# A change to a kernel

A Trainium2 kernel in raw Bass. Each change is traced through the code before it is run; then its result is given, and at the end why.

## The inputs

From the reference program:

~~~python
D_MODEL = 1024
BATCH = 1
SEQ = 512
DEPTH = 2
DEC_BATCH = 1
DEC_SEQ = 256
PAST_LEN = 128
GRID_W = 64
N_BRANCH = 3
BRANCH_WIDTH = D_MODEL // 2
ROPE_THETA = 10000.0
EPS = 1e-6
NEG = -1e30
A_QK_DIM = 64
A_V_DIM = 2 * A_QK_DIM
A_HEADS = BRANCH_WIDTH // A_V_DIM
A_QK_WIDTH = 2 * A_HEADS * A_QK_DIM
Q_BLOCK = 128
B_HEAD_DIM = 64
B_HEADS = BRANCH_WIDTH // B_HEAD_DIM
NA_KH = 8
NA_KW = 16
C_GROUPS = ((128, 1), (512, 4), (2048, 16))
C_HEAD_DIM = 128
C_HEADS_PER_GROUP = BRANCH_WIDTH // C_HEAD_DIM
C_HEADS = len(C_GROUPS) * C_HEADS_PER_GROUP
C_QKV_WIDTH = C_HEADS * C_HEAD_DIM
C_QBLOCK = 64
COL_A_Q = 0
COL_A_K = COL_A_Q + A_QK_WIDTH
COL_A_V = COL_A_K + A_QK_WIDTH
COL_B_Q = COL_A_V + BRANCH_WIDTH
COL_B_K = COL_B_Q + BRANCH_WIDTH
COL_B_V = COL_B_K + BRANCH_WIDTH
COL_C_Q = COL_B_V + BRANCH_WIDTH
COL_C_K = COL_C_Q + C_QKV_WIDTH
COL_C_V = COL_C_K + C_QKV_WIDTH
COL_Z = COL_C_V + C_QKV_WIDTH
COL_G = COL_Z + N_BRANCH * BRANCH_WIDTH
def setup_inputs(seed: int = 0) -> dict:
    key = jax.random.key(seed)
    ks = jax.random.split(key, 22)
    f32 = jnp.float32
    def nrm(k, shape, s):
        return jax.random.normal(k, shape, f32) * s
    def gain(k, shape):
        return 1.0 + 0.02 * jax.random.normal(k, shape, f32)
    return {
        'x_prompt': nrm(ks[0], (BATCH, SEQ, D_MODEL), 1.0),
        'x_sample': nrm(ks[1], (DEC_BATCH, DEC_SEQ, D_MODEL), 1.0),
        'c_prompt': nrm(ks[2], (BATCH, D_MODEL), 1.0),
        'c_sample': nrm(ks[3], (DEC_BATCH, D_MODEL), 1.0),
        'ln_g': gain(ks[4], (DEPTH, D_MODEL)),
        'w_ada': nrm(ks[5], (DEPTH, D_MODEL, 3 * D_MODEL), D_MODEL ** -0.5),
        'b_ada': nrm(ks[6], (DEPTH, 3 * D_MODEL), 0.02),
        'w_in': nrm(ks[7], (DEPTH, D_MODEL, IN_WIDTH), D_MODEL ** -0.5),
        'qn_a': gain(ks[8], (DEPTH, A_QK_DIM)),
        'kn_a': gain(ks[9], (DEPTH, A_QK_DIM)),
        'lam_q1': nrm(ks[10], (DEPTH, A_QK_DIM), 0.1),
        'lam_k1': nrm(ks[11], (DEPTH, A_QK_DIM), 0.1),
        'lam_q2': nrm(ks[12], (DEPTH, A_QK_DIM), 0.1),
        'lam_k2': nrm(ks[13], (DEPTH, A_QK_DIM), 0.1),
        'subln_a': gain(ks[14], (DEPTH, A_V_DIM)),
        'qn_b': gain(ks[15], (DEPTH, B_HEAD_DIM)),
        'kn_b': gain(ks[16], (DEPTH, B_HEAD_DIM)),
        'rpb_b': nrm(ks[17], (DEPTH, B_HEADS, 2 * NA_KH - 1, 2 * NA_KW - 1), 0.1),
        'qn_c': gain(ks[18], (DEPTH, C_HEAD_DIM)),
        'kn_c': gain(ks[19], (DEPTH, C_HEAD_DIM)),
        'w_br': nrm(ks[20], (DEPTH, N_BRANCH, BRANCH_WIDTH, D_MODEL), BRANCH_WIDTH ** -0.5),
        'w_out': nrm(ks[21], (DEPTH, D_MODEL, D_MODEL), D_MODEL ** -0.5),
    }
def setup_inputs(seed=0):
    import zlib
    import numpy as np
    out = dict(_drawn_inputs(seed))
    spreads = {}
    factors = {'ln_g': 6.128,
     'qn_a': 8.0,
     'kn_a': 8.0,
     'lam_q1': 8.0,
     'lam_k1': 8.0,
     'lam_q2': 16.746,
     'lam_k2': 4.44,
     'subln_a': 8.0,
     'qn_b': 8.0,
     'kn_b': 8.0,
     'rpb_b': 8.0,
     'qn_c': 8.0,
     'kn_c': 8.0}
    for name, (base, spread) in spreads.items():
        noise = np.random.default_rng([zlib.crc32(name.encode()), seed]).standard_normal(out[name].shape)
        drawn = base * np.exp(spread * noise) if base else spread * noise
        out[name] = __import__('jax').numpy.asarray(drawn.astype(out[name].dtype))
    for name, factor in factors.items():
        out[name] = (out[name] * factor).astype(out[name].dtype)
    return out
~~~

## The kernel

This version passes the check below. Parts that the changes do not touch are left out, as marked.

~~~python
from contextlib import ExitStack
import math
import numpy as np
import concourse.bass as bass
from concourse import mybir
F32 = mybir.dt.float32
F32R = mybir.dt.float32r
BF16 = mybir.dt.bfloat16
U16 = mybir.dt.uint16
ALU = mybir.AluOpType
ACT = mybir.ActivationFunctionType
AX = mybir.AxisListType
P = 128
D = 1024
DEPTH = 2
SEQ, DEC = 512, 256
TOK = SEQ + DEC
KC = D // P
BW = D // 2
HK = BW // P
# ... lines 21 to 25 left out
LOWEST = -3.0e38
GROUPS = ((0, SEQ // P, SEQ), (SEQ // P, DEC // P, DEC))
COLS = ((0, SEQ), (SEQ, DEC))
HEADS = 4
# ... lines 30 to 49 left out
def layer_units(l):
    out, ada = [], [("a", l, e) for e in range(ADA_GROUPS[l])]
    def head(kind, h, g=0, middle=False):
# ... lines 53 to 64 left out
    for h in range(1, HEADS):
        head("B", h, middle=True)
    for h in range(HEADS):
        for g in range(3):
            head("C", h, g)
            if (h, g) == (0, 1):
                gates_and_merge("B")
# ... lines 72 to 77 left out
UNITS = [u for units in LAYER_UNITS for u in units]
AT = {u: n for n, u in enumerate(UNITS)}
def joint(u):
    return u[0] == "q" and u[2:5] == ("A", 0, 0) and u[5] < JOINT
def bank_key(u):
    return ("score" if joint(u) and u[5] >= 2 else "proj", AT[u] % 2)
BEFORE_IN_BANK, _banks = {}, {}
for _u in UNITS:
    BEFORE_IN_BANK[_u] = _banks.get(bank_key(_u))
    _banks[bank_key(_u)] = _u
MOVES = {("B", 3, 0, 4): range(0, 4), ("B", 3, 0, 5): range(4, 7), ("C", 0, 0, 0): range(7, KC + 1)}
# ... lines 89 to 92 left out
def opened(u):
    if u[0] == "q":
        _, l, kind, h, g, t = u
        if g == 0 and kind in "AB" and h > 0:
            return (l, kind, h - 1, t)
        if g == 0 and kind in "BC" and h == 0:
            return (l, "A" if kind == "B" else "B", 3, t)
# ... lines 100 to 103 left out
    if u[0] == "a":
        n = AT[u] - AT[("q", u[1], "C", 3, 2, 5)]
# ... lines 106 to 108 left out
OPENED = [opened(u) for u in UNITS]
ATT = [a for a in OPENED if a is not None]
AT_TILE = {a: n for n, a in enumerate(OPENED)}
ATT_AT = {a: n for n, a in enumerate(ATT)}
assert len(ATT) == len(set(ATT)) == DEPTH * 3 * HEADS * TILES
def narrow(a):
# ... lines 115 to 120 stand in the diff
        if n >= 3 and OPENED[n - 3] is not None and by_rows(OPENED[n - 3]):
            out.append(("y", OPENED[n - 3]))
        if n >= 2 and UNITS[n - 2][0] in "qa":
            out.append(("t", UNITS[n - 2]))
    return out
# ... lines 126 to 128 left out
TURNED_BEFORE = {e: next((b for b in reversed(TURNED[:n]) if turned_in_narrow(b) == turned_in_narrow(e)), None)
                 for n, e in enumerate(TURNED)}
def pieces_of(u):
# ... lines 132 to 135 left out
    return [({"g": "m", "b": "m"}.get(u[0], u[0]), *u[1:-1], u[-1] // 2)]
FIRST_USE, LAST_USE = {}, {}
for _n, _u in enumerate(UNITS):
    for _p in pieces_of(_u):
        FIRST_USE.setdefault(_p, _n)
# ... lines 141 to 148 left out
STORED = {p: n for n, p in enumerate(p for p in PIECES if p[0] != "a")}
FIRST_PIECES = [[p for p in PIECES if p[:4] == ("q", l, "A", 0)] for l in range(DEPTH)]
BY_NORM = [p for pieces in FIRST_PIECES for p in pieces]
def split_slots():
    out, before = {}, 0
    for n, p in enumerate(PIECES):
        if p in BY_NORM:
            continue
        if p[0] == "a":
            continue
        free = LAST_USE[BEFORE_IN_SLOT[p]] if BEFORE_IN_SLOT[p] else -1
        before = max(before + 1, FIRST_USE[p] - 3 if p[:1] + p[2:4] == ("q", "A", 1) else min(free + 3, FIRST_USE[p] - 3))
# ... lines 161 to 173 left out
    def at(self, event):
        return self.sem, self.value[event]
    def inc(self, event):
        assert self.order[self.told] == event, (self.order[self.told], event)
        self.told += 1
        return self.sem, self.unit
def build(nc, x_in, c_in, w, w_mod, w_first, rows, cols, ada_first, rpb, ident_in, sum_in, rope_a, rope_c, mask_c, mask_s, mask_b, lam_c, y):
    ctx = ExitStack()
    with ctx:
# ... lines 183 to 204 left out
        y_t = sb("y_t", [P, HK, TOK], F32, t_at["yz_lo"])
# ... lines 206 to 220 left out
        bias = [sb(f"bias{b}", [P, 2, 256], F32, slot2 + 4 * (2 * (256 + 160) + 512 * b)) for b in range(4)]
        assert 2 * (256 + 160) + 2048 <= 3 * TOK + 9 * P
        probs = [sb(f"probs{b}", [P, 1024]) for b in range(2)]
# ... lines 224 to 227 left out
        probs_t = sb("probs_t", [P, 768])
# ... lines 229 to 238 left out
        ident = sb("ident", [P, P])
# ... lines 240 to 278 left out
        ps_score = pt("ps_score", 2)
        ps_pt = pt("ps_pt", 2)
        ps_pv = pt("ps_pv", 1)
# ... lines 282 to 346 left out
        act_read = tally("act_read", [u for u in UNITS if u[0] in "qazg"])
# ... lines 348 to 359 left out
        score_ready = tally("score_ready", ATT)
# ... lines 361 to 365 left out
        mix_ready = tally("mix_ready", [a for a in ATT if a[1] == "A"])
        weight_ready = tally("weight_ready", [a for a in ATT if not narrow(a)])
        bias_ready = tally("bias_ready", bias_parts)
        pt_ready = tally("pt_ready", ATT)
        pt_act = tally("pt_act", ATT)
        v_moved = tally("v_moved", [(l, h, t) for l in layers for h in range(HEADS) for t in range(4)], unit=16 * 5)
        pv_ready = tally("pv_ready", ATT)
        y_sq = tally("y_sq", [a for a in ATT if a[1] == "A"])
        y_ln = tally("y_ln", [a for a in ATT if a[1] == "A"])
        y_rstd = tally("y_rstd", [a for a in ATT if a[1] == "A"])
        y_ready = tally("y_ready", [a for a in ATT if by_rows(a)])
        y_out = tally("y_out", [a for a in ATT if not by_rows(a)])
# ... lines 378 to 397 left out
        def move_views(a, spare, n):
            src = a[:, n, 0:SEQ].rearrange("p (x r k) -> p r k x", r=4, k=8) if n < KC else spare
            dst = spare if n == 0 else a[:, n - 1, 0:SEQ]
            return (dst if n == KC else dst.rearrange("p (r k x) -> p r k x", r=4, k=8)), src
        def out_part(k, part):
            return out_early[k][part][:] if k < len(out_early) else (act_hi, act_lo)[part][:, k, :]
        def bank_of(u):
            return (AT[u] % 2) * 512
        def made(u, c0, c1):
            bank = bank_of(u)
            return (ps_proj if bank_key(u)[0] == "proj" else ps_score)[:, bank + c0:bank + c1]
        def tile_of(kind, h, g, part, t):
            if kind == "C" and g == 2:
                return own_v[:, t % 5, :] if part == 2 else own_qk[:, t % 2, part, :]
            b = 2 if kind == "C" and g == 1 else h % 2
            return qkv[b][:, part, t * P:(t + 1) * P]
        def keys_of(kind, t):
# ... lines 415 to 420 stand in the diff
            return 0 if t < 3 else t - 2
        def blocks(kind, t):
            g0, n, keys = GROUPS[group_of(t)]
            if kind == "A":
                return [(b * P, 0, g0 + b, slice(0, P)) for b in range(n)]
            if kind == "B":
                tiles = near_blocks(t) if t < 4 else (4, 5)
                return [(m * 512 + b * P, 0, vt, slice(64 * m, 64 * m + 64))
                        for m in range(2) for b, vt in enumerate(tiles)]
            return ([(b * P, 0, g0 + b, slice(0, P)) for b in range(2)]
                    + [(256 + (g - 1) * P, g, t, slice(0, P)) for g in (1, 2)])
        def near(n):
            first = AT[LAYER_UNITS[UNITS[n][1]][0]]
            back = [n - i if n - i >= first else None for i in range(4)]
            return (*(None if i is None else OPENED[i] for i in back),
                    *(None if i is None else UNITS[i] for i in back[1:]))
        block = ctx.enter_context(nc.Block())
        @block.sync
        def _(sp):
            rel_base = RPB_ALL - (RPB_PAD + 7 * 31 + 15)
            def load_biases(l, h):
                if h == 0:
                    sp.wait_ge(*xn_ready.at((l, 1, KC - 1)))
                else:
                    sp.wait_ge(*bias_ready.at((l, h - 1, 3)))
                for m in range(2):
                    src = rpb[l, 2 * h + m]
                    sp.dma_start(rel_p[:, m, :], bass.AP(src.tensor, src.offset + (rel_base + 8 - RP),
                                                         [[1, 16], [31, 8], [1, RP]])).then_inc(rel_p_in.sem, 16)
                for m in range(2):
                    src = rpb[l, 2 * h + m]
                    for j in range(2):
                        sp.dma_start(rel_s[64 * j:64 * j + 64, m, :],
                                     bass.AP(src.tensor, src.offset + (rel_base + 2 + j - RS),
                                             [[31, 4], [4, 16], [1, RS]])).then_inc(rel_s_in.sem, 16)
            def move_values(l, h, t):
                sp.wait_ge(*act_read.at(("q", l, "C", h, 0, t)))
                dst = qkv[h % 2]
                for j, s, n in ((0, 112, 16), (0, 0, 16), (1, 16, 32), (2, 48, 32), (3, 80, 32)):
                    at = 32 * t + (s + 16) % P % 32
                    sp.dma_start(dst[at:at + n, 2, j * P:(j + 1) * P], v_new[s:s + n, t, :]).then_inc(v_moved.sem, 16)
            def load_first(k):
                if first_slots[k] in first_slots[:k]:
                    sp.wait_ge(*first_done.at(first_slots.index(first_slots[k])))
                sp.dma_start(first_ada[k][:], w_first[k]).then_inc(first_in[k], 16)
            for k in range(KC):
                sp.dma_start(merged[:, k, :], x_in[:, k, :]).then_inc(x_loaded[k], 16)
            for dst, src in ((ada_b, ada_first), (sums, sum_in)):
                sp.dma_start(dst[:], src).then_inc(first_small_in, 16)
            sp.dma_start(col[:], cols[0]).then_inc(*col_in.inc(0))
            load_first(0)
            for p in PIECES:
                b = SLOT_OF[p]
                if p == PIECES[1]:
                    load_first(1)
                    sp.dma_start(row_lam[:], rows[0, 768:1024].partition_broadcast(P)).then_inc(*lam_in.inc(0))
                    sp.dma_start(row[:], rows[0, 0:768].partition_broadcast(P)).then_inc(*row_in.inc(0))
                    load_first(2)
                if p == PIECES[2]:
                    for k in range(3, KC - 2):
                        load_first(k)
                    for dst, src in ((ident, ident_in), (cos_a, rope_a)):
                        sp.dma_start(dst[:], src).then_inc(consts_in, 16)
                    for k in range(KC - 2, KC):
                        load_first(k)
                if p in PIECES[2:4]:
                    sp.wait_ge(*first_done.at(b - 2))
                if p == PIECES[4]:
                    for dst, src in ((mb_bits, mask_b), (cos_c, rope_c), (mc_bits, mask_c), (ms_bits, mask_s)):
                        sp.dma_start(dst[:], src).then_inc(later_in, 16)
                if p[0] == "q" and p[5] == 0:
                    if p[2] == "B" and p[3] > 1:
                        load_biases(p[1], p[3] - 1)
                    if p[2:5] == ("C", 0, 0):
                        load_biases(p[1], HEADS - 1)
# ... lines 496 to 499 left out
                if before:
                    sp.wait_ge(*proj_ready.at(UNITS[LAST_USE[BEFORE_IN_SLOT[p]]]))
                if p[0] == "a":
                    sp.dma_start(w_ada[b][:], w_mod[sum(ADA_GROUPS[:p[1]]) + p[2]]).then_inc(*w_in[b].inc(p))
                else:
                    sp.dma_start(w_raw[b][:, 0:WIDTH[p[0]]], w[STORED[p], :, 0:WIDTH[p[0]]]).then_inc(*w_in[b].inc(p))
# ... lines 506 to 508 left out
        def _(pool):
# ... lines 510 to 512 left out
            def biases(l, h):
                for part, last in enumerate((2, 3, 4, 5)):
# ... lines 515 to 518 left out
                    if h > 0:
                        pool.wait_ge(*masked.at((l, "B", h - 1, last)))
# ... lines 521 to 542 left out
        def _(pe):
# ... lines 544 to 550 left out
            def claim(u):
                before = BEFORE_IN_BANK[u]
                if bank_key(u)[0] == "score" and u[1] > 0:
                    pe.wait_ge(*ntop_ready.at((u[1] - 1, "C", HEADS - 1, TILES - 1)))
# ... lines 555 to 565 left out
            def first_columns(k):
# ... lines 567 to 569 left out
                columns_of(ps_pv, k % 2 * 256, 256, first_ada[k]).then_inc(*first_done.inc(k))
# ... lines 571 to 576 left out
            def joint_tiles(l):
                units = LAYER_UNITS[l][:JOINT]
                slots = [SLOT_OF[p] for p in pieces_of(units[0])]
                def one(u, k):
                    t, b = u[5], slots[k // 4]
                    for n, (s, m) in enumerate(((0, 0), (0, 1), (1, 0))):
# ... lines 583 to 586 left out
                def ready(k):
                    if (l, k) == (0, 0):
                        pe.wait_ge(begin_lo_ready, 1)
                    elif k == 4 or k == (1 if l == 0 else 0):
# ... lines 591 to 620 left out
            def mean_squares(l, half):
                c0, n = COLS[half]
                pe.wait_ge(*sq_added.at((l, last_square(l, half))))
                pe.matmul(ps_pt[:, half * 512:half * 512 + n], ones[:], sq_sum[:, c0:c0 + n], start=True, stop=True
                          ).then_inc(*ms_ready.inc((l, half)))
            def scores(a):
                l, kind, h, t = a
                g0, n, _ = GROUPS[group_of(t)]
                keys = keys_of(kind, t)
                last = ("q", l, kind, h, 2, t) if kind == "C" else ("q", l, kind, h, 0, g0 + n - 1)
# ... lines 631 to 637 stand in the diff
                    v = qkv[h % 2][:, 1, :]
                    for g in range(3):
                        c0, m = (0, keys) if g == 0 else (keys + (g - 1) * P, P)
                        for i in range(4):
                            k = tile_of("C", h, g, 1, t)
                            if g == 0:
                                k = bass.AP(v.tensor, v.offset + 32 * i,
                                            [v.ap[0], [32 * ((i + 1) % 4 - i), 2], [P, 4], [1, 32]])
                            op = pe.matmul(ps_score[32 * i:32 * i + 32, c0:c0 + m],
                                           tile_of("C", h, g, 0, t)[:, 32 * i:32 * i + 32], k, start=True, stop=True)
                elif kind == "C":
                    for g in range(3):
                        lo, m = (0, keys) if g == 0 else (keys + (g - 1) * P, P)
                        kk = qkv[h % 2][:, 1, g0 * P:g0 * P + keys] if g == 0 else tile_of("C", h, g, 1, t)
                        op = pe.matmul(ps_score[:, lo:lo + m], tile_of("C", h, g, 0, t), kk, start=True, stop=True)
                else:
                    for m in range(2):
                        rows_ = slice(64 * m, 64 * m + 64)
                        q, k = qkv[h % 2][rows_, 0, t * P:(t + 1) * P], qkv[h % 2][rows_, 1, g0 * P:g0 * P + keys]
                        if kind == "B" and t < 4:
# ... lines 658 to 677 stand in the diff
                if narrow(a):
                    pe.wait_ge(*v_moved.at((l, h, 3)))
                    for n in range(4):
                        _, g, vt, vc = blk[n]
                        for i in range(4):
                            op = pe.matmul(ps_pv[32 * i:32 * i + 32, 0:P],
                                           probs_t[:, n * P + 32 * i:n * P + 32 * i + 32],
                                           tile_of(kind, h, g, 2, (i + n) % 4 if n < 2 else vt),
                                           start=n == 0, stop=n == 3)
                    op.then_inc(*pv_ready.inc(a))
                    return
                if kind == "B":
                    for n in range(2):
# ... lines 691 to 698 stand in the diff
                        sta, mov = (pt, v) if kind == "A" else (v, pt)
                        op = pe.matmul(ps_pv[:, 0:P], sta, mov, start=n == 0, stop=n == len(blk) - 1)
                op.then_inc(*pv_ready.inc(a))
            def turn_y(a):
# ... lines 703 to 705 left out
                pe.transpose(turned_y(a), y_tok[:], ident[:]).then_inc(*turned_t.inc(("y", a)))
            def turn_unit(u):
                if TURNED_BEFORE[("t", u)]:
                    pe.wait_ge(*turned_out.at(TURNED_BEFORE[("t", u)]))
                if u[0] == "q":
                    pe.wait_ge(*qk_ready.at(u))
                    pe.transpose(ps_tr[:, 0:P], qk[:, 0:P], ident[:])
                    op = pe.transpose(ps_tr[:, P:2 * P], qk[:, P:2 * P], ident[:])
# ... lines 714 to 724 left out
            for n, u in enumerate(UNITS):
                l = u[1]
                a0, a1, a2, a3, u1, u2, u3 = near(n)
                at = n - AT[LAYER_UNITS[l][0]]
                if joint(u):
                    if u[5] == 0:
                        joint_tiles(l)
                    continue
                def between(k):
                    for after, t in late_turns.get(at, ()):
# ... lines 735 to 750 stand in the diff
                        pe.wait_ge(*hi_moved.at((l, k + 2)))
                        pe.wait_ge(*lo_moved.at((l, k + 2)))
                    if u == ("q", l, "A", 0, 0, JOINT) and k < KC - 1:
                        pe.wait_ge(*lo_ready.at((l, 1, k + 1)))
# ... lines 755 to 761 left out
                if u[0] == "q":
                    _, _, kind, h, g, t = u
# ... lines 764 to 772 left out
                elif u[0] == "a":
# ... lines 774 to 805 left out
        def _(act):
# ... lines 807 to 811 left out
            def high_part(p):
                b, n, c0 = SLOT_OF[p], WIDTH[p[0]], 0
                act.wait_ge(*w_in[b].at(p))
                if p == PIECES[0]:
                    c0 = 384
                    act.activation(w_hi[b][:, 0:c0], w_raw[b][:, 0:c0], ACT.Copy).then_inc(begin_hi_ready, 1)
                act.activation(w_hi[b][:, c0:n], w_raw[b][:, c0:n], ACT.Copy).then_inc(*w_hi_ready.inc(p))
            def squares(l, n):
# ... lines 820 to 823 left out
                dst = sq_sum[:, c0:c0 + m] if n < 2 else sq_new[n % 3][:, 0:m]
                act.activation(dst, merged[:, f, c0:c0 + m], ACT.Square).then_inc(*sq_all.inc((l, n)))
# ... lines 826 to 828 left out
            def copy_first(k):
# ... lines 830 to 832 left out
                act.activation(first_row[:, k % 2, :], ps_pv[:, k % 2 * 256:k % 2 * 256 + 256],
                               ACT.Copy).then_inc(*first_copied.inc(k))
            def roots(l, half):
                c0, n = COLS[half]
                act.wait_ge(*ms_ready.at((l, half)))
                act.activation(rstd_all[:, c0:c0 + n], ps_pt[:, c0:c0 + n], ACT.Ln,
                               bias=eps[:], scale=1.0 / D).then_inc(*ln_all.inc((l, half)))
# ... lines 840 to 842 left out
            def normed_high(l, half, k):
# ... lines 844 to 846 left out
                act.activation(act_hi[:, at, c0:c0 + n], normed[:, at, c0:c0 + n], ACT.Identity,
                               bias=mod[:, k, half:half + 1]).then_inc(*hi_ready.inc((l, half, k)))
# ... lines 849 to 876 left out
            def move_high(l, n):
                act.wait_ge(*proj_ready.at(("q", l, "B", 3, 0, 3)))
                if n > 0:
                    act.wait_ge(*hi_moved.at((l, n - 1)))
                dst, src = move_views(act_hi, yz_hi[:, 0, 0:SEQ], n)
                act.activation(dst, src, ACT.Copy).then_inc(*hi_moved.inc((l, n)))
            def turn_out(u):
                act.wait_ge(*turned_t.at(("t", u)))
                if u[0] == "q":
                    _, _, kind, h, g, t = u
                    if kind == "C" and g == 2:
                        dst = own_qk[:, t % 2, :, :]
                    else:
                        dst = qkv[2 if kind == "C" and g == 1 else h % 2][:, 0:2, t * P:(t + 1) * P]
                    if kind == "C" and g == 0 and t < 4:
                        v = qkv[h % 2][:, 0, t * P:(t + 1) * P]
                        src = ps_tr[:, 0:256].rearrange("p (a b) -> p a b", a=2)
                        act.activation(bass.AP(v.tensor, v.offset, [v.ap[0], [TOK + 16, 2], [1, 112]]), src[:, :, 0:112],
                                       ACT.Copy)
                        act.activation(bass.AP(v.tensor, v.offset + 112, [v.ap[0], [TOK - 112, 2], [1, 16]]),
                                       src[:, :, 112:P], ACT.Copy).then_inc(*turned_out.inc(("t", u)))
                        return
                    if kind == "B" and t < 4:
# ... lines 900 to 902 left out
                        act.activation(bass.AP(v.tensor, v.offset + first, [v.ap[0], [step, 2], [1, 64]]),
                                       ps_tr[:, 0:P].rearrange("p (g j) -> p g j", g=2), ACT.Copy)
                        act.activation(dst[:, 1, :], ps_tr[:, P:2 * P], ACT.Copy).then_inc(*turned_out.inc(("t", u)))
                        return
                    act.activation(dst, ps_tr[:, 0:256].rearrange("p (a b) -> p a b", a=2),
                                   ACT.Copy).then_inc(*turned_out.inc(("t", u)))
                else:
                    if u[2] >= 2:
                        act.wait_ge(*mod_summed.at((*u[:2], u[2] - 2)))
                    act.activation(mod_new[:, u[2] % 2, :], ps_tr[:, 0:6], ACT.Copy).then_inc(*turned_out.inc(("t", u)))
            def turn_out_y(a):
                l, kind, h, t = a
                act.wait_ge(*turned_t.at(("y", a)))
                act.activation(y_t[:, h, t * P:(t + 1) * P], turned_y(a), ACT.Copy,
# ... lines 917 to 932 stand in the diff
                if u[0] == "q":
                    _, _, kind, h, g, t = u
                    if heads_first(u):
                        segs = SEGS[kind]
                        d = 256 // segs
                        if items.index(u) >= 2:
                            act.wait_ge(*newton_step.at((items[items.index(u) - 2], 2)))
                        for s in range(segs):
                            op = act.activation(square[:, s * d:(s + 1) * d], made(u, s * d, (s + 1) * d), ACT.Square,
                                                accum_out=squares_of(u)[:, s:s + 1])
                        op.then_inc(*sq_ready.inc(u))
                    else:
                        act.activation(square[:], made(u, 0, 256), ACT.Square).then_inc(*sq_ready.inc(u))
                    dst = v_new[:, t, :] if kind == "C" and g == 0 and t < 4 else tile_of(kind, h, g, 2, t)
                    act.activation(dst, made(u, 256, 384), ACT.Copy).then_inc(*act_read.inc(u))
                elif u[0] == "a":
                    act.activation(mod_row[:, u[2] % 2, :], ps_proj[:, bank:bank + ADA], ACT.Copy).then_inc(*act_read.inc(u))
                else:
                    i = u[3]
                    m = COLS[i % 2][1]
# ... lines 953 to 956 left out
            def rstds(u):
# ... lines 958 to 961 left out
                act.activation(rstd_ln[:, 0:segs], squares_of(u), ACT.Ln, bias=eps[:],
                               scale=1.0 / d).then_inc(*ln_ready.inc(u))
                act.wait_ge(*ln_ready.at(u))
                act.activation(roots_of(u), rstd_ln[:, 0:segs], ACT.Exp,
                               scale=-0.5).then_inc(*rstd_ready.inc(u))
            def copy_probs(a):
# ... lines 968 to 975 stand in the diff
                keys = keys_of(kind, t)
                pr = probs[n % 2]
                act.wait_ge(*ntop_ready.at(a))
                if kind == "C":
                    m = keys + 256
                    op = act.activation(pr[:, 0:m], pr[:, 0:m], ACT.Exp, bias=ntop[:, n % 4, 0:1],
                                        accum_out=den[:, n % 4, 0:1])
                else:
                    for m in range(2):
                        dst = pr[:, 512 * m:512 * m + keys]
                        src = ps_score[:, 512 * m:512 * m + keys] if kind == "A" else dst
                        op = act.activation(dst, src, ACT.Exp, bias=ntop[:, n % 4, m:m + 1],
                                            accum_out=den[:, n % 4, m:m + 1])
                op.then_inc(*exp_ready.inc(a))
            def y_rstds(a):
                n = ATT_AT[a]
                act.wait_ge(*pv_ready.at(a))
                act.wait_ge(*rden_ready.at(a))
                act.activation(square[:, 0:P], ps_pv[:, 0:P], ACT.Square, scale=rden[:, n % 4, 0:1],
                               accum_out=y_ss[:, 0:1]).then_inc(*y_sq.inc(a))
                act.wait_ge(*y_sq.at(a))
                act.activation(y_ss[:, 1:2], y_ss[:, 0:1], ACT.Ln, bias=eps[:],
                               scale=1.0 / P).then_inc(*y_ln.inc(a))
                act.wait_ge(*y_ln.at(a))
                act.activation(y_ss[:, 2:3], y_ss[:, 1:2], ACT.Exp, scale=-0.5).then_inc(*y_rstd.inc(a))
            def gated_high(u):
# ... lines 1002 to 1004 left out
                if u[2:] == ("B", 0):
                    act.wait_ge(*lo_moved.at((u[1], KC)))
                if u[2:] == ("B", 4):
                    act.wait_ge(*v_moved.at((u[1], 0, 3)))
                act.activation(yz_hi[:, i // 2, c0:c0 + m], prod[:, i % 2, 0:m], ACT.Copy
# ... lines 1010 to 1017 left out
            def out_high(l, k):
                if k == 0:
                    act.wait_ge(*pv_ready.at((l, "C", HEADS - 1, TILES - 1)))
# ... lines 1021 to 1023 left out
                act.activation(out_part(k, 0), merged[:, k, :], ACT.Copy).then_inc(*out_hi_ready.inc((l, k)))
# ... lines 1025 to 1051 left out
            for n, u in enumerate(UNITS):
                l = u[1]
                a0, a1, a2, a3, u1, u2, u3 = near(n)
# ... lines 1055 to 1059 left out
                if u[0] == "q" and u1 is not None and u1[0] == "b":
                    act.preload_act_table_set("natural_log_exp_and_others")
                if u1 is not None and (u1[0] in "qa" or opens_gates(u1)):
                    take(u1)
                if u1 is not None and u1[0] == "q":
# ... lines 1065 to 1079 stand in the diff
                    act.preload_act_table_set("sigmoid_and_others")
                if u1 is not None and u1[0] in "zg" and not opens_gates(u1):
                    take(u1)
                if u1 is not None and u1[0] == "z":
                    gated_high(u1)
# ... lines 1085 to 1092 left out
                if u1 is not None and u1[0] == "b" and u[0] == "o":
# ... lines 1094 to 1096 left out
                if u[0] == "q" and u[2] == "B":
                    for i in MOVES.get(u[2:], ()):
                        move_high(l, i)
                if u1 is not None and u1[0] == "o":
# ... lines 1101 to 1108 left out
        def _(dve):
# ... lines 1110 to 1183 left out
                dve.scalar_tensor_tensor(out=normed[:, slot_of("A", half, k), c0:c0 + n],
                                         in0=merged[:, k, c0:c0 + n],
                                         scalar=gain[:, k, half:half + 1], in1=rstd_all[:, c0:c0 + n],
                                         op0=ALU.mult, op1=ALU.mult).then_inc(*xn_ready.inc((l, half, k)))
# ... lines 1188 to 1230 left out
            def item_begin(u):
                _, _, kind, h, g, t = u
# ... lines 1233 to 1255 left out
            def item_end(u):
                _, _, kind, h, g, t = u
# ... lines 1258 to 1287 left out
            def tops(a):
                l, kind, h, t = a
                n = ATT_AT[a]
                grp = group_of(t)
                keys = keys_of(kind, t)
                tp = top[:, n % 4, :]
                pr = probs[n % 2]
# ... lines 1295 to 1301 stand in the diff
                elif kind == "B":
                    dve.wait_ge(*bias_ready.at((l, h, bias_part(t))))
# ... lines 1304 to 1310 stand in the diff
                        op.then_inc(*masked.inc(a))
                    dve.wait_ge(*masked.at(a))
                else:
                    table, w0 = (mc, t * 256) if grp == 0 else (ms, (1 - (t - 4)) * P)
                    mine = (8 if grp == 0 else 3) * P
                    settle()
                    dve.tensor_tensor_reduce(pr[:, 0:keys], ps_score[:, 0:keys], table[:, w0:w0 + keys], 1.0, LOWEST,
                                             ALU.add, ALU.max, tp[:, 0:1]).then_inc(*masked.inc(a))
                    dve.wait_ge(*masked.at(a))
                    settle()
                    dve.tensor_tensor_reduce(pr[:, keys:keys + 256], ps_score[:, keys:keys + 256],
                                             table[:, mine:mine + 256], 1.0, tp[:, 0:1], ALU.add, ALU.max,
                                             tp[:, 1:2]).then_inc(*top_ready.inc(a))
                if kind != "B":
                    dve.wait_ge(*top_ready.at(a))
                src = tp[:, 1:2] if kind == "C" else tp
                dst = ntop[:, n % 4, 0:1] if kind == "C" else ntop[:, n % 4, :]
                dve.tensor_scalar(dst, src, -1.0, None, ALU.mult).then_inc(*ntop_ready.inc(a))
            def divisors(a):
                l, kind, h, t = a
                i = ATT_AT[a]
                keys = keys_of(kind, t)
                n = 1 if kind == "C" else 2
                dve.wait_ge(*exp_ready.at(a))
                dve.reciprocal(rden[:, i % 4, 0:n], den[:, i % 4, 0:n]).then_inc(*rden_ready.inc(a))
                dve.wait_ge(*rden_ready.at(a))
                if narrow(a):
                    return
                if kind != "A":
                    for m in range(n):
                        part = probs[i % 2][:, 512 * m:512 * m + keys] if kind == "B" else probs[i % 2][:, 0:keys + 256]
                        op = dve.tensor_scalar(part, part, rden[:, i % 4, m:m + 1], None, ALU.mult)
                    op.then_inc(*weight_ready.inc(a))
                else:
                    dve.scalar_tensor_tensor(out=mix[:, i % 4, :], in0=rden[:, i % 4, 1:2], scalar=lam[:, 3:4],
                                             in1=den[:, i % 4, 0:1], op0=ALU.mult, op1=ALU.mult
                                             ).then_inc(*mix_ready.inc(a))
                    dve.wait_ge(*mix_ready.at(a))
                    pr = probs[i % 2]
                    dve.scalar_tensor_tensor(out=pr[:, 0:keys], in0=pr[:, 512:512 + keys],
                                             scalar=mix[:, i % 4, 0:1], in1=pr[:, 0:keys], op0=ALU.mult,
                                             op1=ALU.add).then_inc(*weight_ready.inc(a))
            def scale_y(a):
                n = ATT_AT[a]
                rows_before = [b for b in ATT[:n] if by_rows(b)]
                if rows_before:
                    dve.wait_ge(*turned_t.at(("y", rows_before[-1])))
                if narrow(a):
                    dve.wait_ge(*pv_ready.at(a))
# ... lines 1360 to 1366 left out
            def modulate(u):
                _, l, e = u
# ... lines 1369 to 1373 left out
            def gate(u):
# ... lines 1375 to 1385 left out
                else:
                    dve.wait_ge(*y_out.at(last))
# ... lines 1388 to 1396 left out
            def move_low(l, n):
                dve.wait_ge(*proj_ready.at(("q", l, "B", 3, 0, 3)))
                if n > 0:
                    dve.wait_ge(*lo_moved.at((l, n - 1)))
                dst, src = move_views(act_lo, yz_hi[:, 1, 0:SEQ], n)
                dve.tensor_copy(dst, src).then_inc(*lo_moved.inc((l, n)))
            def merge(u):
                _, l, kind, i = u
# ... lines 1405 to 1471 left out
            for n, u in enumerate(UNITS):
                l = u[1]
                a0, a1, a2, a3, u1, u2, u3 = near(n)
# ... lines 1475 to 1478 left out
                if u == ("q", 0, "B", 0, 0, 0):
# ... lines 1480 to 1483 left out
                if u3 is not None and u3[0] == "a":
                    modulate(u3)
                if u1 is not None and u1[0] == "q":
                    item_begin(u1)
                if u1 is not None and u1[0] == "z":
                    gate(u1)
                if u2 is not None and u2[0] == "z":
# ... lines 1491 to 1502 stand in the diff
                    low_part(SPLIT_IN[n - 1])
                if u[0] == "q" and u[2] == "B":
                    for i in MOVES.get(u[2:], ()):
                        move_low(l, i)
# ... lines 1507 to 1510 left out
                if u1 is not None and u1[0] == "b" and u[0] == "o":
                    begin_output(l)
                if u1 is not None and u1[0] == "o":
# ... lines 1514 to 1532 left out
def _masks():
# ... lines 1534 to 1546 left out
    _, sample = _order()
# ... lines 1548 to 1556 left out
def _strip(m, c0, n=P):
# ... lines 1558 to 1578 left out
def _weights(w_in, w_br, w_out):
# ... lines 1580 to 1582 left out
    for p, at in STORED.items():
        l = p[1]
        if p[0] == "q":
            _, _, kind, h, g, half = p
# ... lines 1587 to 1640 left out
~~~

## The check

Each version is built for the chip and then run in the instruction-level simulator with its race detector on. The run must end, and the outputs must be finite and agree with the reference within bounds. A version can fail by a data race, a semaphore race, a deadlock, NaN or inf, wrong values, a read of memory that it has not written, or a refusal by the build. The simulator fills memory that was never written with NaN and refuses most reads of bytes that still belong to an earlier tile.

## Change 1, to the kernel above

~~~diff
--- before.py
+++ after.py
@@ -115,6 +115,28 @@
     return a[1] == "C" and a[3] < GROUPS[0][1]
 def by_rows(a):
     return a[1] == "A" or narrow(a)
+def b_groups(l):
+    return [AT[u] for u in ([("q", l, "B", h, 0, t) for h in range(1, HEADS) for t in (1, 3, 5)]
+                            + [("q", l, "C", 0, 0, t) for t in (1, 3, 5)] + [("q", l, "C", 0, 1, t) for t in (1, 3)])]
+def paired(a):
+    return a[1] == "B"
+def second(a):
+    return paired(a) and a[3] % 2 == 1
+def mate(a):
+    return (*a[:3], a[3] + 1) if paired(a) and a[3] % 2 == 0 else a
+def steps():
+    out = [{} for _ in range(6)]
+    for n, a in enumerate(OPENED):
+        if a is None:
+            continue
+        at = [n, n + 1, n + 2] * 2
+        if paired(a):
+            groups, p = b_groups(a[0]), 3 * a[2] + a[3] // 2
+            at = groups[p:p + 3] + [g + a[3] % 2 for g in groups[p:p + 3]]
+        for d, i in zip(out, at):
+            d.setdefault(i, []).append(a)
+    return out
+SCORED, CROSSED, VALUED, TOPPED, COPIED, TAKEN = steps()
 def turned_events():
     out = []
     for n, u in enumerate(UNITS):
@@ -415,6 +437,14 @@
             return 256 if kind in "BC" else GROUPS[group_of(t)][2]
         def turned_y(a):
             return ps_pt[:, 512:512 + P] if narrow(a) else ps_tr[:, 0:P]
+        def score_at(a, m):
+            return 512 * m + (256 if second(a) else 0)
+        def crossed_probs(a):
+            return ps_pt[:, 512:1024] if second(a) else ps_pt[:, 0:512]
+        def probs_block(a, n):
+            if second(a):
+                return probs[0][:, 512 * (n // 2) + 256 + n % 2 * P:512 * (n // 2) + 256 + (n % 2 + 1) * P]
+            return probs_t[:, n * P:(n + 1) * P]
         def near_blocks(t):
             return (t, t + 1) if t < 3 else (0, 3)
         def bias_part(t):
@@ -631,7 +661,7 @@
                 pe.wait_ge(*turned_out.at(("t", last)))
                 if (kind, h, t) == ("A", 0, 0):
                     pe.wait_ge(*dve_read.at(("q", l, "A", 0, 0, JOINT - 1)))
-                if ATT_AT[a]:
+                if ATT_AT[a] and not second(a):
                     before = ATT[ATT_AT[a] - 1]
                     pe.wait_ge(*(exp_ready if before[1] == "A" else ntop_ready).at(before))
                 if narrow(a):
@@ -658,20 +688,21 @@
                             v = qkv[h % 2][rows_, 1, :]
                             b0, b1 = near_blocks(t)
                             k = bass.AP(v.tensor, v.offset + b0 * P, [v.ap[0], [(b1 - b0) * P, 2], [1, P]])
-                        op = pe.matmul(ps_score[:, 512 * m:512 * m + keys], q, k, start=True, stop=True)
+                        c0 = score_at(a, m)
+                        op = pe.matmul(ps_score[:, c0:c0 + keys], q, k, start=True, stop=True)
                 op.then_inc(*score_ready.inc(a))
             def turn_probs(a):
                 kind, t = a[1], a[3]
                 pe.wait_ge(*(exp_ready if narrow(a) else weight_ready).at(a))
-                if ATT_AT[a]:
+                if ATT_AT[a] and not second(a):
                     pe.wait_ge(*pt_act.at(ATT[ATT_AT[a] - 1]))
                 for n, (c0, *_rest) in enumerate(blocks(kind, t)):
-                    op = pe.transpose(ps_pt[:, n * P:(n + 1) * P], probs[ATT_AT[a] % 2][:, c0:c0 + P], ident[:])
+                    op = pe.transpose(crossed_probs(a)[:, n * P:(n + 1) * P], probs[ATT_AT[a] % 2][:, c0:c0 + P], ident[:])
                 op.then_inc(*pt_ready.inc(a))
             def values(a):
                 l, kind, h, t = a
                 pe.wait_ge(*pt_act.at(a))
-                if ATT_AT[a]:
+                if ATT_AT[a] and not second(a):
                     before = ATT[ATT_AT[a] - 1]
                     pe.wait_ge(*(y_ready if by_rows(before) else y_out).at(before))
                 blk = blocks(kind, t)
@@ -691,8 +722,9 @@
                         for m in range(2):
                             _, g, vt, vc = blk[2 * m + n]
                             j = 2 * m + n
-                            op = pe.matmul(ps_pv[vc, 0:P], tile_of(kind, h, g, 2, vt)[:, vc],
-                                           probs_t[:, j * P:(j + 1) * P], start=n == 0, stop=n == 1)
+                            c0 = P if second(a) else 0
+                            op = pe.matmul(ps_pv[vc, c0:c0 + P], tile_of(kind, h, g, 2, vt)[:, vc], probs_block(a, j),
+                                           start=n == 0, stop=n == 1)
                 else:
                     for n, (_, g, vt, vc) in enumerate(blk):
                         pt, v = probs_t[:, n * P:(n + 1) * P], tile_of(kind, h, g, 2, vt)
@@ -735,16 +767,16 @@
                         if k == after:
                             turn_unit(("q", l, "A", 0, 0, t))
                     if k == 1:
-                        if a0 is not None:
-                            scores(a0)
+                        for a in SCORED.get(n, ()):
+                            scores(a)
                         if a3 is not None and a3[1] == "A":
                             turn_y(a3)
-                        if a2 is not None:
-                            values(a2)
+                        for a in VALUED.get(n, ()):
+                            values(a)
                         if a3 is not None and narrow(a3):
                             turn_y(a3)
-                        if a1 is not None:
-                            turn_probs(a1)
+                        for a in CROSSED.get(n, ()):
+                            turn_probs(a)
                         if u2 is not None and u2[0] in "qa" and at not in late_turns:
                             turn_unit(u2)
                     if u == ("q", l, "C", 0, 0, 0) and k < KC - 1:
@@ -917,16 +949,17 @@
                                scale=sub_gain[:] if kind == "A" else 1.0).then_inc(*turned_out.inc(("y", a)))
             def take_y(a):
                 l, kind, h, t = a
-                act.wait_ge(*pv_ready.at(a))
+                act.wait_ge(*pv_ready.at(mate(a)))
+                c1 = P if second(a) else 0
                 if kind == "B" and t < 4:
                     v = y_t[:, h, :]
                     for c0, first, n in ((0, 4 * t + 2, 4),) if t < 3 else ((0, 0, 2), (64, 14, 2)):
                         dst = bass.AP(v.tensor, v.offset + first, [v.ap[0], [1, n], [P, 4], [16, 8]])
-                        op = act.activation(dst, ps_pv[:, c0:c0 + 32 * n].rearrange("p (x r k) -> p x r k", x=n, r=4),
+                        op = act.activation(dst, ps_pv[:, c1 + c0:c1 + c0 + 32 * n].rearrange("p (x r k) -> p x r k", x=n, r=4),
                                             ACT.Copy)
                     op.then_inc(*y_out.inc(a))
                 else:
-                    act.activation(y_t[:, h, t * P:(t + 1) * P], ps_pv[:, 0:P], ACT.Copy).then_inc(*y_out.inc(a))
+                    act.activation(y_t[:, h, t * P:(t + 1) * P], ps_pv[:, c1:c1 + P], ACT.Copy).then_inc(*y_out.inc(a))
             def take(u):
                 bank = bank_of(u)
                 act.wait_ge(*proj_ready.at(u))
@@ -968,8 +1001,12 @@
                 n = min(512, len(blocks(a[1], a[3])) * P)
                 act.wait_ge(*pt_ready.at(a))
                 if ATT_AT[a]:
-                    act.wait_ge(*pv_ready.at(ATT[ATT_AT[a] - 1]))
-                act.activation(probs_t[:, 0:n], ps_pt[:, 0:n], ACT.Copy).then_inc(*pt_act.inc(a))
+                    act.wait_ge(*pv_ready.at(ATT[ATT_AT[a] - (2 if second(a) else 1)]))
+                if second(a):
+                    by_head = [v.rearrange("p (m k) -> p m k", m=2) for v in (probs[0][:], crossed_probs(a))]
+                    act.activation(by_head[0][:, :, 256:512], by_head[1], ACT.Copy).then_inc(*pt_act.inc(a))
+                else:
+                    act.activation(probs_t[:, 0:n], ps_pt[:, 0:n], ACT.Copy).then_inc(*pt_act.inc(a))
             def exps(a):
                 kind, t = a[1], a[3]
                 n = ATT_AT[a]
@@ -1065,15 +1102,15 @@
                     rstds(u1)
                 if a3 is not None and by_rows(a3):
                     turn_out_y(a3)
-                if a0 is not None:
-                    exps(a0)
-                if a2 is not None:
-                    if a2[1] == "A":
-                        y_rstds(a2)
-                    elif not by_rows(a2):
-                        take_y(a2)
-                if a1 is not None:
-                    copy_probs(a1)
+                for a in TOPPED.get(n, ()):
+                    exps(a)
+                for a in TAKEN.get(n, ()):
+                    if a[1] == "A":
+                        y_rstds(a)
+                    elif not by_rows(a):
+                        take_y(a)
+                for a in COPIED.get(n, ()):
+                    copy_probs(a)
                 if u2 is not None and u2[0] in "qa":
                     turn_out(u2)
                 if opens_gates(u):
@@ -1295,7 +1332,9 @@
                 before = UNITS[AT_TILE[a] - 1]
                 if before[0] == "b":
                     dve.wait_ge(*(dve_read if before[2] == "A" else part_ready).at(before))
-                dve.wait_ge(*score_ready.at(a))
+                dve.wait_ge(*score_ready.at(mate(a)))
+                if paired(a) and ATT_AT[a]:
+                    dve.wait_ge(*pt_ready.at(ATT[ATT_AT[a] - 2]))
                 if kind == "A":
                     dve.tensor_reduce(tp, ps_score[:].rearrange("p (m k) -> p m k", m=2)[:, :, 0:keys], AX.X,
                                       ALU.max).then_inc(*top_ready.inc(a))
@@ -1304,7 +1343,8 @@
                     settle()
                     for m in range(2):
                         s = slice(512 * m, 512 * m + keys)
-                        op = dve.tensor_tensor_reduce(pr[:, s], ps_score[:, s], bias[bias_part(t)][:, m, :], 1.0, LOWEST,
+                        c0 = score_at(a, m)
+                        op = dve.tensor_tensor_reduce(pr[:, s], ps_score[:, c0:c0 + keys], bias[bias_part(t)][:, m, :], 1.0, LOWEST,
                                                       ALU.add, ALU.max, tp[:, m:m + 1])
                         if m == 0:
                             continue
@@ -1491,12 +1531,12 @@
                     gated_low(u2)
                 if u1 is not None and u1[0] == "b":
                     merge(u1)
-                if a0 is not None:
-                    tops(a0)
+                for a in TOPPED.get(n, ()):
+                    tops(a)
                 if u1 is not None and u1[0] == "q":
                     item_end(u1)
-                if a0 is not None:
-                    divisors(a0)
+                for a in TOPPED.get(n, ()):
+                    divisors(a)
                 if a2 is not None and by_rows(a2):
                     scale_y(a2)
                 if n - 1 in SPLIT_IN:
~~~

### Trace

1. The hunks in order, without judgement.
- `b_groups`, `paired`, `second`, `mate`, `steps`: B tiles are handled in pairs (t, t+1), each step on listed units. `SCORED`, `CROSSED`, `VALUED` serve PE; `TOPPED`, `COPIED`, `TAKEN` serve ACT and DVE, a unit later for the odd tile.
- `score_at`, `crossed_probs`, `probs_block`: odd tiles use ps_score columns 256:512 and 768:1024, ps_pt bank 1, and probs[0] columns 256:512 and 768:1024.
- `scores`: no wait for the odd tile, new columns.
- `turn_probs`, `values`: waits dropped for the odd tile; ps_pv columns 128:256.
- PE loop: loops over the new tables.
- `take_y`: waits `pv_ready.at(mate(a))`, column offset c1.
- `copy_probs`: odd tile waits `pv_ready` two tiles back and writes probs[0].
- ACT loop: new tables.
- `tops`: `score_ready.at(mate(a))`, plus a `pt_ready` wait two tiles back.
- DVE loop: new tables.

2. Schedule by hand. `b_groups(l)` has 9 + 3 + 2 = 14 entries. Pair p = 3h + t//2 takes groups p, p+1, p+2; the last p is 11 and uses entry 13, so the slice is always full.
- (B,0,0/1): scored at q B 1 t=1, crossed at t=3, valued at t=5.
- (B,0,2/3): scored at q B 1 t=3, crossed at q B 1 t=5, valued at q B 2 t=1.
- (B,0,4/5): scored at q B 1 t=5, crossed at q B 2 t=1, valued at q B 2 t=3.
- (B,3,4/5): scored at C 0 0 t=5, crossed at C 0 1 t=1, valued at C 0 1 t=3.
All indices exist.

3. ps_score. Does DVE read a bank while PE writes the odd half? `tops` waits `score_ready.at(mate(a))`, the odd tile's increment, so both tiles' matmuls are complete. The next even tile waits `ntop_ready` of the previous odd tile, the last DVE reader. B exps read `dst` in probs, not PSUM. `start=True` on the odd half clears only written-bits, as the Trainium skill's PSUM page says, and the even half never accumulates again. Closed.

4. ps_pt. The even tile goes to bank 0 and the odd to bank 1. The even turn waits `pt_act` of the previous odd tile, whose ACT copy follows the previous even copy. PE writing bank 1 while ACT reads bank 0 touches different banks. Closed.

5. ps_pv. Odd values write columns 128:256 of the same bank. The odd `start` clears bits after both even accumulation steps were issued, and matmuls complete in program order. `take_y` of the even tile waits the odd tile's `pv_ready`; the next pair waits `y_out` of the odd tile. No bank conflict.

6. probs. Each A head has six tiles and a layer holds 24, so even B tiles land on probs[0] and odd ones on probs[1]. keys = 256, so `tops` writes 0:256 and 512:768, while the odd copy writes 256:512 and 768:1024: disjoint. The odd copy waits `pv_ready.at(ATT[i-2])`, the previous pair's odd tile, which read the same columns. `tops` of tile i waits `pt_ready` of i-2, the last transpose from that buffer. The copy views are both [P, 2, 256], and `probs_block` gives 256 + 512*(n//2) + 128*(n%2), matching the written order. Closed.

7. Deadlock? At group g, DVE `tops` of pair p waits the turn of pair p-1 on PE at g. That turn waits `weight_ready` from the earlier group or its next unit, and PE's `values` of p-2 at g wait copies from the earlier group or its next unit. No wait points forward. Biases for head 3 need masked (B,2,5), topped at C 0 0 t=0, before (B,3,0) is topped at C 0 0 t=1. No cycle in the printed lines.

8. Do the operands of the delayed `values` still exist? Values read `tile_of(kind, h, g, 2, vt)`, which is qkv[h % 2][:, 2, vt*128...]. For (B,0,3), `near_blocks(3)` returns `(0, 3)`, so vt = 0 is read: qkv[0][:, 2, 0:128]. This happens on PE at unit q B 2 t=1, in `between(1)`.
Writer: `take(("q", l, "B", 2, 0, 0))` ends with `act.activation(dst, made(u, 256, 384), ACT.Copy)`, where dst is `tile_of("B", 2, 0, 2, 0)` = qkv[0][:, 2, 0:128]. The bytes are the same.
ACT runs it at the unit after q B 2 t=0, as `take(u1)`, ahead of that unit's exps, takes and copies.

9. Does some wait put the write after the read? `take` waits `proj_ready.at(u)` for q B 2 t=0, which PE signals before starting unit t=1, hence before `values((l,"B",0,3))`. The branch waits in `take` are at most `newton_step`, a DVE norm step. The earlier ACT work at unit q B 2 t=0 includes exps of (B,0,5), take of (B,0,1) and copy of (B,0,3). The copy waits `pv_ready` of (B,0,1). None waits `pv_ready` of (B,0,3). A later `take_y` does, but it follows the write in the queue.

10. Is the opposite order enforced? `values` wait `pt_act` of (B,0,3), copied before that `take`, and the even tile waits `y_out` of (B,0,1), also earlier. Unit t=1 uses the other projection bank, as `AT[u] % 2` alternates with the adjacent unit, so its bank predecessor is not t=0. The read and the write are unordered in the printed lines, and the write may replace head 0's values with head 2's.

11. Before the change (B,0,3) was opened at q B 1 t=3 and valued two units later, within head 1, ahead of any head 2 write. (B,0,5), whose values ran later, reads only tiles 4 and 5. Moving tile 3 past the head boundary created the overlap. Tile 2 reads tiles 2 and 3, which units t=2 and t=3 of head 2 rewrite after `values` at t=1. The same hazard recurs for (B,1,3) against head 3. For (B,2,3), valued at C 0 0 t=1, `move_values` DMAs into qkv[0] wait only `act_read` of the C unit.

12. Weighing. Bank use, probs columns, waits and group indices hold. The fault is the missing order between PE's read of V tile 0 for (B,0,3) and ACT's copy of V tile 0 for head 2, present on each schedule as an unordered pair. The race detector should report it before any comparison of values; wrong values would be the secondary symptom. The forecast is a data race on qkv[0].

Verdict before the run: it fails with a data race (chance of passing: 5 in 100).

### Result

The version failed with a data race.

~~~text
RaceCondition: Single-core race (core 0)
READ(qkv0_72) without proper synchronization with prior op WRITE(qkv0_72) which is Activation instruction #508, but this READ is only synchronized with Activation instructions through #505.
Prior Instruction I-18244 : ACT Activation out=[dt.float32@qkv0_72_set+1536:[[2304, 128], [1, 128]]] in=[dt.float32@ps_proj_set+256:[[1024, 128], [1, 128]], 0, 1, 0] func=ActivationFunctionType.Copy  update:S[act_read]++1
Current Instruction I-3510 :  PE Matmult wait:S[pt_act]>=28 out=[dt.float32@ps_pv_set+128:[[512, 64], [1, 128]]] in=[dt.float32@probs0_97_set+256:[[1024, 128], [1, 128]], dt.float32@qkv0_72_set+1536:[[2304, 128], [1, 64]]] start_tensor_calc=True stop_tensor_calc=False tile_size=(128, 64) tile_position=(0, 0) 
~~~

## Trying a fix

Steps 8 to 10 found it. The `Current Instruction` is PE's `values` read of `qkv0_72`+1536 for (B,0,3), behind `pt_act`>=28 (24 A tiles and four B). The `Prior Instruction` is ACT's #508, the V copy ending `take`; PE is synchronised only through #505.

~~~diff
--- before.py
+++ after.py
@@ -977,4 +977,6 @@
                     else:
                         act.activation(square[:], made(u, 0, 256), ACT.Square).then_inc(*sq_ready.inc(u))
+                    if g == 0 and t == 0 and ((kind == "B" and h > 1) or (kind == "C" and h == 0)):
+                        act.wait_ge(*pv_ready.at((u[1], "B", (h - 2) % HEADS, 3)))
                     dst = v_new[:, t, :] if kind == "C" and g == 0 and t < 4 else tile_of(kind, h, g, 2, t)
                     act.activation(dst, made(u, 256, 384), ACT.Copy).then_inc(*act_read.inc(u))
~~~

`pv_ready` of (B,0,3) and (B,1,3) now precedes the V copies of heads 2 and 3. For C head 0 it precedes `act_read`, hence the `move_values` DMAs. PE's `values` at t=1 need only ACT copies and takes of the unit before, so no cycle shows. That assumes units t=0 and t=1 are adjacent; a left-out unit between them would deadlock. Later bias timing through left-out pool and split lines is the other risk. A pass is likelier. Chance of passing: 77 in 100.

The patched version passed the check.

The run confirms the one wait: no race, deadlock or wrong value; the patched version was not run on a chip. It cures the fault. It gives up ACT's freedom to run ahead of `values`, also for C head 0, whose t=0 copy goes to `v_new` and only whose DMAs needed it. The forecast's "need only ACT copies and takes of the unit before" is false: (B,0,2)'s copy comes at q B 1 t=5. Adjacency of t=0 and t=1 was assumed from left-out lines.

## Why change 1 failed

The rule comes from the message and the code: two engines' accesses to the same bytes, at least one of them a write, need a wait or a chain of waits that orders one after the other. Before the change the `values` of (B,0,3) came two units after q B 1 t=3, within head 1, so PE order followed by `proj_ready` of q B 2 t=0 protected them. A chip is at risk too, since the Trainium skill's big-picture page calls unsynchronised access to shared memory a real hazard; the failing version was not run there.

The trace in hindsight. The forecast was right, and by the reported cause. Steps 8 to 10 decided it, and they hold. Recounting `b_groups` gives 14 entries, as step 2 has it.

Step 1's "no wait for the odd tile" is too wide: `scores` drops the wait on the previous tile but keeps its `turned_out` wait. Step 9's point where PE signals `proj_ready` rests on left-out lines.

The message settles the doubt of step 10. The failing run did not reach the siblings in step 11, (B,1,3) against head 3 and (B,2,3) against `move_values`. The patched version orders both with the same line, the DMAs through `act_read`.

To carry over. When a change delays the last reader of a reused buffer, such as one picked by `h % 2`, recompute for each tile the unit of its last read, wrap-around neighbours such as tile 0 included, and check that the next writer is ordered after that read, directly or through other waits, and not just after an earlier projection.
